# A change to a kernel

A Trainium2 kernel in raw Bass. Each change is traced through the code before it is run; then its result is given, and at the end why.

## The inputs

From the reference program:

~~~python
D_MODEL = 1024
BATCH = 1
SEQ = 256
DEPTH = 2
N_MIXERS = 3
D_PLE = 256
NORM_EPS = 1e-6
Q_BLOCK = 128
NEG_INF = -1e30
MLA_HEADS = 16
MLA_Q_RANK = 384
MLA_KV_RANK = 256
MLA_NOPE = 64
MLA_ROPE = 32
MLA_V = 64
ROPE_THETA = 10000.0
DIL_PATTERNS = ((128, 1), (512, 4), (2048, 16))
DIL_GROUPS = len(DIL_PATTERNS)
DIL_HEADS = 16
DIL_HEAD_DIM = 64
REL_BUCKETS = 32
REL_MAX_DIST = 2048
FOX_HEADS = 16
FOX_HEAD_DIM = 64
D_FF = -(-8 * D_MODEL // (3 * 256)) * 256
HEAD_DIM = 64
N_MIX_HEADS = D_MODEL // HEAD_DIM
CONV_WIDTH = D_MODEL // 4
CONV_GROUPS = CONV_WIDTH // HEAD_DIM
RET_HEADS = (N_MIX_HEADS - CONV_GROUPS) // 2
MOBA_HEADS = N_MIX_HEADS - CONV_GROUPS - RET_HEADS
RET_WIDTH = RET_HEADS * HEAD_DIM
MOBA_WIDTH = MOBA_HEADS * HEAD_DIM
IN_COLS = 4 * RET_WIDTH + 3 * MOBA_WIDTH + 3 * CONV_WIDTH
CONV_K = 3
RET_CHUNK = 128
MOBA_BLOCK = 256
MOBA_TOPK = 3
MOBA_Q_CHUNK = 16
REL_MAX_DIST_2 = 128
ROPE_BASE = 10000.0
DN_ALPHA = (2.0 * DEPTH) ** 0.25
def setup_inputs(seed=0):
    out = dict(first_inputs(seed))
    for name, value in second_inputs(seed + 1).items():
        if name != "x":
            out[name + "_2"] = value
    return out
def setup_inputs(seed=0):
    import zlib
    import numpy as np
    out = dict(_drawn_inputs(seed))
    spreads = {}
    factors = {'rel_bias_2': 4.709}
    for name, (base, spread) in spreads.items():
        noise = np.random.default_rng([zlib.crc32(name.encode()), seed]).standard_normal(out[name].shape)
        drawn = base * np.exp(spread * noise) if base else spread * noise
        out[name] = jnp.asarray(drawn.astype(out[name].dtype))
    for name, factor in factors.items():
        out[name] = (out[name] * factor).astype(out[name].dtype)
    return out
~~~

## The kernel

This version passes the check below. Parts that the changes do not touch are left out, as marked.

~~~python
from contextlib import ExitStack, contextmanager
import math
import numpy as np
import concourse.bass as bass
from concourse import mybir
F32 = mybir.dt.float32
F32R = mybir.dt.float32r
I32 = mybir.dt.int32
BF16 = mybir.dt.bfloat16
ALU = mybir.AluOpType
ACT = mybir.ActivationFunctionType
AX = mybir.AxisListType
P = 128
SEQ = 256
TB = SEQ // P
D = 1024
KT = D // P
D_FF = 2816
FT = D_FF // P
BANK = 512
W = 2048
SLOTS = 6
GROUP = 6
LEAD = 4
HOLD = 3
LANES = 3
MLA_Q, MLA_KV, NOPE, ROPE, MLA_V = 384, 256, 64, 32, 64
MLA_A = MLA_Q + MLA_KV + ROPE
MLA_HD = NOPE + ROPE
MLA_GROUP = 4
MLA_STEPS = 16 // MLA_GROUP
DIL = ((128, 1), (512, 4), (2048, 16))
NG = len(DIL)
PAIRS = 8
HD = 64
RH = 6
RW = RH * HD
BUCKETS = 32
CAUSAL_W = P + 2 * P
SPAN = 3 * P
NEG = -1e30
RMS_EPS, LN_EPS = 1e-6, 1e-5
# ... lines 43 to 45 left out
PROJ_N, FFN_OUT_N = KT // 2, FT // 2
# ... lines 47 to 62 left out
PIECES = tuple((0, kt * BANK, BANK, kt) for kt in range(4)) + tuple((1, kt * BANK, BANK, kt) for kt in range(4)) + (
    (2, 0, 4 * (MLA_A - BANK), 0), (2, 4 * (MLA_A - BANK), 4 * (MLA_A - BANK), 4))
# ... lines 65 to 70 stand in the diff
C_L2 = C_TAIL1 + TAIL1
C_L3 = C_L2 + len(MIX2_WIDTHS) + TAIL2
FIRST = (C_TAIL0, C_TAIL1, C_L2 + len(MIX2_WIDTHS), C_L3 + len(MIX2_WIDTHS))
C_WO = FIRST
C_IN = tuple(c + PROJ_N for c in FIRST)
C_OUT = tuple(c + FT for c in C_IN)
# ... lines 77 to 90 stand in the diff
Y_AT = {("wo", 0): (3, 5), ("wo", 1): (0, 3), ("out", 0): (0, 4), ("out", 1): (0, 4), ("out", 2): (0, 4), ("out", 3): (0, 4)}
PAIRS_AT = ((4, 5), (6, 7), (2, 3))
# ... lines 93 to 100 left out
D_TILE = (0, 1, 0)
# ... lines 102 to 108 stand in the diff
def turn_at(t):
    return TURN_AT.get(t, (4, 5, 6, 7))
# ... lines 111 to 117 stand in the diff
    return {"wo": lambda: C_WO[l] + PROJ_N, "out": lambda: C_OUT[l] + FFN_OUT_N, "proj": lambda: C_PROJ[l] + 1}[name]() - 1
def rows_before(t):
# ... lines 120 to 126 stand in the diff
    bias_tiles = nc.dram_tensor("bias_tiles", [heads_all, P, 2 * P], F32, kind="Internal").ap()
    ctx = ExitStack()
    with ctx:
        def sb(name, shape, dt=F32, at=ctx):
            return at.enter_context(nc.sbuf_tensor(name, shape, dt))
        def sem(name):
            return ctx.enter_context(nc.semaphore(name))
        with ExitStack() as part:
            raw = sb("raw", [P, SLOTS, W], F32, part)
        w_lo = sb("w_lo", [P, SLOTS, W], F32R)
        w_hi = sb("w_hi", [P, SLOTS, W], F32R)
        h = sb("h", [P, TB, D])
        t1 = sb("t1", [P, TB, D])
        xt_both = sb("xt_both", [P, 2, KT, SEQ], F32R)
        xt_hi, xt_lo = xt_both[:, 0], xt_both[:, 1]
        ot_hi = sb("ot_hi", [P, KT, SEQ], F32R)
        ot_lo = sb("ot_lo", [P, KT, SEQ], F32R)
        p_raw = sb("p_raw", [P, 2, 2, SEQ])
        gbuf = sb("gbuf", [P, 2, D])
        ident = sb("ident", [P, P])
        mask = sb("mask", [P, CAUSAL_W])
        gains = sb("gains", [P, len(GAINED), KT])
        fconv = sb("fconv", [P, 2, FT, 3])
        mconv = sb("mconv", [P, 2, 2, 3])
        rcos = sb("rcos", [P, TB, HD // 2])
        rsin = sb("rsin", [P, TB, HD // 2])
        pos_i = sb("pos_i", [P, TB], I32)
        pos_f = sb("pos_f", [P, TB])
        inv_f = sb("inv_f", [P, ROPE // 2])
        cos_p = sb("cos_p", [P, TB, ROPE // 2])
        sin_p = sb("sin_p", [P, TB, ROPE // 2])
        stat = sb("stat", [P, 3 * TB])
        bn6 = sb("bn6", [P, TB, 2, 6])
        mv = sb("mv", [P, TB, 2])
        var = sb("var", [P, 2 * RH])
        rstd = sb("rstd", [P, 2 * RH])
        newton = sb("newton", [P, 2 * RH])
        nhalf = sb("nhalf", [P, 2 * RH])
# ... lines 165 to 172 left out
        preset = sb("preset", [P, 5])
        with ExitStack() as part:
            ht_hi = sb("ht_hi", [P, FT, SEQ], F32R, part)
            ht_lo = sb("ht_lo", [P, FT, SEQ], F32R, part)
            rb_ffn = sb("rb_ffn", [P, SEQ], F32, part)
# ... lines 178 to 184 stand in the diff
            rtmp = sb("rtmp", [P, 4, TB, MLA_GROUP, ROPE // 2], F32, part)
# ... lines 186 to 201 left out
        with ExitStack() as part:
# ... lines 203 to 206 left out
            mqk = sb("mqk", [P, RH // 2, 2, SEQ], F32, part)
# ... lines 208 to 213 stand in the diff
        cv = lanes[:, :, :, :].rearrange("p a l t -> p (a l t)")[:, 0:4 * SEQ].rearrange("p (b f t) -> p b f t", b=2, f=2)
        def by_head(a, k):
            return a.rearrange("p (h k) -> p h k", k=k)
        psum = ctx.enter_context(nc.psum_tensor("psum", [P, 8, BANK], F32))
        flat = psum[:, :, :].rearrange("p b n -> p (b n)")
        logits = psum[:, 2:2 + RH, 0:CAUSAL_W]
        near, far = slice(0, P), slice(P, CAUSAL_W)
        ret_stats = psum[:, 2, RW:RW + 6 * RH].rearrange("p (k n) -> p k n", n=2 * RH)
# ... lines 222 to 227 stand in the diff
        landed = [sem(f"landed{s}") for s in range(SLOTS)]
        piece_in = [sem(f"piece{k}_in") for k in range(len(PIECES))]
        piece_hi = sem("piece_hi")
        piece_lo = sem("piece_lo")
        a0_ready = sem("a0_ready")
        hi_split = sem("hi_split")
        lo_split = sem("lo_split")
        chunk_used = sem("chunk_used")
# ... lines 236 to 241 stand in the diff
        bias_src_in = sem("bias_src_in")
        table_set = sem("table_set")
        bias_made = sem("bias_made")
        brow_out = sem("brow_out")
# ... lines 246 to 256 left out
        r_ready = sem("r_ready")
        r_turned = sem("r_turned")
        ra_ready = sem("ra_ready")
        turned = sem("turned")
        turned_hi = sem("turned_hi")
        xt_ready = sem("xt_ready")
        squared = sem("squared")
        h_squared = sem("h_squared")
# ... lines 265 to 269 left out
# ... lines 270 to 276 stand in the diff
# ... lines 277 to 337 left out
        def _(sp):
            def load_x(tb):
                sp.dma_start(h[:, tb, :], x[tb * P:(tb + 1) * P, :]).then_inc(x_in[tb], 16)
            def stream(name, i, u, c):
                width = STAGE_WIDTHS[name][u]
                off = sum(STAGE_WIDTHS[name][:u])
                if c >= SLOTS:
                    sp.wait_ge(chunk_used, c - SLOTS + 1)
                src = weights[name][i, :, off:off + width]
                sp.dma_start(raw[:, c % SLOTS, 0:width], src).then_inc(landed[c % SLOTS], 16)
# ... lines 348 to 370 stand in the diff
                    for u in range(len(widths)):
                        if c == C_ROWS:
                            sp.wait_ge(brow_out, NG + 1)
                            for g in range(NG + 1):
# ... lines 375 to 381 stand in the diff
                    cols = slice(half * BANK, (half + 1) * BANK)
                    sp.wait_ge(rows_ready, rows_of(len(TURN_TILES), tb, half))
                    sp.dma_start(out[tb * P:(tb + 1) * P, cols], h[:, tb, cols]).then_inc(stored, 16)
            sp.wait_ge(stored, 16 * 2 * TB)
        @block.gpsimd
        def _(pool):
            for k, (c, at, n, _) in enumerate(PIECES):
                cols = slice(at, at + n)
# ... lines 390 to 397 stand in the diff
        @block.tensor
        def _(pe):
            def mm(dst, lhsT, rhs, start, stop):
                return nc.tensor.matmul(dst, lhsT, rhs, start=start, stop=stop)
            def split_x(dst, x_hi, x_lo, hi, lo, start, stop):
                mm(dst, x_hi, hi, start, False)
                mm(dst, x_hi, lo, False, False)
                return mm(dst, x_lo, hi, False, stop)
# ... lines 406 to 409 left out
            def chunk(c, cols):
                if c >= C_MLA:
                    pe.wait_ge(lo_split, c + 1 - C_MLA)
                s = c % SLOTS
                n = W // cols
# ... lines 415 to 421 stand in the diff
                for tb in range(TB):
                    tok = slice(tb * P, (tb + 1) * P)
# ... lines 424 to 427 left out
                ins.then_inc(chunk_used, 1)
# ... lines 429 to 560 left out
            def turn_tiles(t, tb, src, wait=False):
                for k, (b, bank, kts) in enumerate(turn_parts(t, tb)):
                    if wait:
                        pe.wait_ge(rows_ready, rows_of(t, tb, k))
                    for n, kt in enumerate(kts):
                        ins = nc.tensor.transpose(psum[:, bank, n * P:(n + 1) * P], src[:, tb, kt * P:(kt + 1) * P], ident[:, :])
                    ins.then_inc(turned, 1)
            def turn_r(count, t):
                pe.wait_ge(r_ready, count)
                for tb in range(TB):
                    ins = mm(psum[:, R_AT[t], tb * P:(tb + 1) * P], rstd[:, tb:tb + 1].to_broadcast([P, P]), ident[:, :], True, True)
                ins.then_inc(r_turned, 1)
            xt = (xt_hi, xt_lo)
            def ffn(l):
                t = T_FFN[l]
                held = BEGUN[t]
                def hidden_tile(u, second=lambda: None):
# ... lines 578 to 580 left out
# ... lines 581 to 587 stand in the diff
# ... lines 588 to 600 left out
            def ple(l, t, then):
# ... lines 602 to 610 left out
                proj = chunk(C_PROJ[l], D)
                wide_block(0, 0, *proj, 1, ot, proj_at).then_inc(y0_ready, 1)
# ... lines 613 to 659 stand in the diff
# ... lines 660 to 698 left out
            def mla_sum(step, bank_free):
# ... lines 700 to 707 left out
                for hh in range(MLA_GROUP):
# ... lines 709 to 712 left out
                    mm(psum[rows, 7, off + P:off + SEQ], v_rows[:, step % 2, 0, hh, :], probT0[:, far, :], True, False)
                    ins = mm(psum[rows, 7, off + P:off + SEQ], v_rows[:, step % 2, 1, hh, :], probT0[:, far + 1, :], False, True)
# ... lines 715 to 722 stand in the diff
            mla_turn(1)
            mla_sum(0, lambda: pe.wait_ge(brow_out, NG + 1))
# ... lines 725 to 818 left out
            def d_step(pair):
# ... lines 820 to 826 left out
                for n in range(3):
# ... lines 828 to 834 stand in the diff
# ... lines 835 to 837 left out
            last = PAIRS - 1
            d_scores(last, 1)
            pe.wait_ge(d_ready, 2)
            pe.wait_ge(d_maxed, 4 * last + 1)
# ... lines 842 to 954 left out
        def _(act):
# ... lines 956 to 965 left out
            def turn_hi_block(t, dst, tb):
                tok = slice(tb * P, (tb + 1) * P)
                for b, at, kts in turn_parts(t, tb):
                    act.wait_ge(turned, BANKS_BEFORE[t] + b + 1)
                    for n, kt in enumerate(kts):
                        src = psum[:, at, n * P:(n + 1) * P]
                        if t in GAINED:
                            ins = nc.scalar.activation(dst[:, kt, tok], src, ACT.Copy, scale=table_of(gains, GAINED, t, kt))
                    if t not in GAINED:
                        ins = nc.scalar.activation(dst[:, kts.start:kts.stop, tok],
                                                   psum[:, at, 0:len(kts) * P].rearrange("p (k t) -> p k t", t=P), ACT.Copy)
                    ins.then_inc(turned_hi, 1)
# ... lines 978 to 980 left out
            def h_squares(tb):
                squares(tb, h[:, tb, :], 2 * TB + tb).then_inc(h_squared, 1)
# ... lines 983 to 1016 left out
            def ffn(l):
# ... lines 1018 to 1022 left out
                for u in range(FT):
                    if u >= held:
                        k = (u - held) % LANES
                        first = PAIRS_AT[k][0]
                        act.wait_ge(chunk_used, C_IN[l] + u + 1)
                        nc.scalar.activation(rest[:, k], psum[:, first:first + 2, SEQ:2 * SEQ], ACT.Copy).then_inc(rest_ready, 1)
# ... lines 1029 to 1031 left out
                    if u == 0:
# ... lines 1033 to 1038 stand in the diff
                for m in range(1, FFN_OUT_N - 1):
                    ahead(C_OUT[l] + m, LEAD)
                last = C_OUT[l] + FFN_OUT_N - 1
# ... lines 1042 to 1062 left out
            def hi_piece(count=1):
                for k in range(pieces[0], pieces[0] + count):
                    c, at, n, _ = PIECES[k]
# ... lines 1066 to 1113 stand in the diff
                if at == 0:
                    ahead(c)
                    act.wait_ge(ra_ready, 1)
# ... lines 1117 to 1158 left out
            def mla_pT(step):
                act.wait_ge(p_turned, step + 1)
                nc.scalar.activation(probT0[:, :, :].rearrange("p j q -> p (j q)"), flat[:, 0:3 * BANK],
                                     ACT.Copy).then_inc(pt_ready, 1)
            def mla_out(step):
                act.wait_ge(o_scaled, step + 1)
                nc.scalar.activation(ot_hi[:, bass.ds(2 * step, 2), :].rearrange("p j t -> p (j t)"), psum[:, 7, :],
# ... lines 1166 to 1173 stand in the diff
            mla_pT(0)
# ... lines 1175 to 1264 left out
            for u in range(6):
# ... lines 1266 to 1272 stand in the diff
            last = PAIRS - 1
# ... lines 1274 to 1354 left out
        def _(dve):
            v = nc.vector
            steps = [0, None, 0]
            def step(ins):
                steps[0] += 1
                ins.then_inc(dve_step, 1)
                dve.wait_ge(dve_step, steps[0] if steps[1] is None else steps[0] + steps[1] * steps[2])
# ... lines 1362 to 1370 left out
            def rsqrt_begin(rounds):
                for a, y, half, w in rounds:
                    v.tensor_scalar(half, a, -0.5, None, ALU.mult)
                    ins = v.tensor_scalar(w.bitcast(I32), a.bitcast(I32), 1, None, ALU.logical_shift_right)
                step(ins)
                for a, y, half, w in rounds:
                    ins = v.tensor_scalar(y.bitcast(I32), w.bitcast(I32), -1, 0x5F3759DF, ALU.mult, ALU.add)
                return ins
# ... lines 1379 to 1390 left out
            def rsqrt_of(src, eps):
                rounds = [of_col(k) for k in src]
                for k in src:
                    ins = v.tensor_scalar(var[:, k:k + 1], src[k], eps, None, ALU.add)
                step(ins)
# ... lines 1396 to 1402 stand in the diff
            def rms_r():
                rms_rs[0] += 1
                dve.wait_ge(h_squared, TB * rms_rs[0])
                rsqrt_of({k: stat[:, 2 * TB + k:2 * TB + k + 1] for k in range(TB)}, RMS_EPS).then_inc(r_ready, 1)
# ... lines 1407 to 1436 left out
            def turn_lo_block(t, hi, lo, tb, hi_here=False):
                tok = slice(tb * P, (tb + 1) * P)
                for b, at, kts in turn_parts(t, tb):
                    if hi_here:
                        dve.wait_ge(turned, BANKS_BEFORE[t] + b + 1)
                        for n, kt in enumerate(kts):
                            ins = v.tensor_scalar(hi[:, kt, tok], psum[:, at, n * P:(n + 1) * P],
                                                  table_of(gains, GAINED, t, kt), None, ALU.mult)
                        ins.then_inc(turned_hi, 1)
                    dve.wait_ge(turned_hi, BANKS_BEFORE[t] + b + 1)
                    tiles = lambda a: a[:, kts.start:kts.stop, tok]
                    wide = lambda a: a[:, 0:len(kts) * P].rearrange("p (k t) -> p k t", t=P)
                    if t in GAINED:
                        for n, kt in enumerate(kts):
                            ins = v.scalar_tensor_tensor(lo[:, kt, tok], psum[:, at, n * P:(n + 1) * P],
                                                         table_of(gains, GAINED, t, kt),
                                                         hi[:, kt, tok].bitcast(F32), ALU.mult, ALU.subtract)
                    else:
                        ins = v.tensor_tensor(tiles(lo), wide(psum[:, at, :]), tiles(hi).bitcast(F32), ALU.subtract)
                    ins.then_inc(xt_ready, 1)
            def turn_lo(t, hi, lo):
                for tb in range(TB):
                    turn_lo_block(t, hi, lo, tb)
            def ffn(l):
                t = T_FFN[l]
                held = BEGUN[t]
                def tile(u, i):
# ... lines 1464 to 1490 left out
                    v.tensor_tensor(lo, up, hi.bitcast(F32), ALU.subtract).then_inc(hidden_ready, 1)
                full = PAIRED[l] // LANES
# ... lines 1493 to 1497 left out
# ... lines 1498 to 1503 stand in the diff
                for tb in range(TB):
# ... lines 1505 to 1507 left out
                    for half in range(2):
                        cols = slice(half * BANK, (half + 1) * BANK)
# ... lines 1510 to 1512 left out
            def layer_norm(y, load, t=None):
                for tb in range(TB):
# ... lines 1515 to 1533 left out
                    for half in range(2):
                        cols = slice(half * BANK, (half + 1) * BANK)
                        v.scalar_tensor_tensor(h[:, tb, cols], rows[:, cols], rstd[:, tb:tb + 1], gbuf[:, 1, cols],
                                               ALU.mult, ALU.add).then_inc(rows_ready, 1)
                    if t is not None:
                        turn_lo_block(t, xt_hi, xt_lo, tb)
            def rotate(x1, x2, cos, sin, tmp):
# ... lines 1541 to 1543 left out
# ... lines 1544 to 1555 stand in the diff
            c3 = float(np.float32(two_pi - c1 - c2))
# ... lines 1557 to 1568 left out
# ... lines 1569 to 1590 stand in the diff
# ... lines 1591 to 1597 left out
            def mla_kT(at, bank=5):
                dve.wait_ge(k_turned, at + 1)
                v.tensor_copy(kT[:, :, :].rearrange("p h t -> p (h t)"),
                              flat[0:MLA_HD, bank * BANK:(bank + 2) * BANK]).then_inc(k_ready, 1)
# ... lines 1602 to 1607 stand in the diff
                                                msk.unsqueeze(1).to_broadcast([P, MLA_GROUP, k]), ALU.mult, ALU.add))
# ... lines 1609 to 1696 left out
            rms_r()
            r_rows(rb_ffn, 3, T_FFN1)
# ... lines 1699 to 1704 stand in the diff
# ... lines 1705 to 1777 left out
                v.tensor_tensor(ot_lo[:, 3:6, :].rearrange("p j t -> p (j t)"), flat[:, 4 * BANK:4 * BANK + 3 * SEQ],
                                ot_hi[:, 3:6, :].rearrange("p j t -> p (j t)").bitcast(F32), ALU.subtract).then_inc(m_ready, 1)
# ... lines 1780 to 1782 left out
# ... lines 1783 to 1789 stand in the diff
# ... lines 1790 to 1807 left out
    causal = np.concatenate([tri, np.zeros((P, P), np.float32), tri], axis=1)
# ... lines 1809 to 1811 left out
    decay = (np.concatenate([far[:, :, 0:P], far], axis=2) * HD ** -0.5).astype(np.float32)
# ... lines 1813 to 1824 left out
def pad(chunk, width=W):
    full = np.zeros((P, width), chunk.dtype)
# ... lines 1827 to 1830 left out
def paired(w, n, left, right, step=P):
    return [tile(w, range(0, KT), np.r_[left + j * step:left + j * step + P, right + j * step:right + j * step + P])
            for j in range(n)]
def begun(w, twos, n, left, right, step=P):
    out = []
    for j in range(0, 2 * twos, 2):
        cols = np.concatenate([np.arange(at + u * step, at + u * step + P) for u in (j, j + 1) for at in (left, right)])
# ... lines 1838 to 1850 left out
    out["w_mla_heads"] = [[tile(uq, range(0, 3), slice(i * nq, (i + 1) * nq)),
                           tile(uk, range(0, 2), slice(i * nk, (i + 1) * nk)),
                           tile(uv, range(0, 2), slice(i * nk, (i + 1) * nk))] for i in range(MLA_STEPS)]
# ... lines 1854 to 1858 left out
    steps = []
    for i in range(PAIRS):
        at = lambda g, kind: (3 * g + kind) * D + i * P
# ... lines 1862 to 1876 left out
def kernel(**inputs):
# ... lines 1878 to 1883 left out
    c_gain = np.concatenate([feat(a["mla_q_norm"][0]), feat(a["mla_kv_norm"][0]), ones[:, 0:3]], axis=1)
    by_turn = {T_MLA: feat(norm_g[0, 0]), T_MLA_C: c_gain, T_FFN0: feat(norm_g[0, 2]),
# ... lines 1886 to 1891 stand in the diff
    arrays["gain_rows"] = np.stack([norm_g[0, 1], norm_g[0, 3], norm_g[1, 1], norm_g[1, 3]] + [
# ... lines 1893 to 1905 left out
    build(nc, weights=streams, out=out, **aps)
    got = run_bass_kernel_spmd(nc, [{**arrays, **weights}], core_ids=[0])
    return got.results[0]["out"].reshape(1, SEQ, D)
~~~

## The check

Each version is built for the chip and then run in the instruction-level simulator with its race detector on. The run must end, and the outputs must be finite and agree with the reference within bounds. A version can fail by a data race, a semaphore race, a deadlock, NaN or inf, wrong values, a read of memory that it has not written, or a refusal by the build. The simulator fills memory that was never written with NaN and refuses most reads of bytes that still belong to an earlier tile.

## Change 1, to the kernel above

~~~diff
--- before.py
+++ after.py
@@ -65,6 +65,7 @@
 C_MLA = 3
 C_ROWS = C_MLA + 3 + SLOTS
 K_FIRST_AT = 1
+WARM = 12
 C_TAIL0 = C_MLA + MLA_STEPS * 3
 C_DIL = C_TAIL0 + TAIL1
 C_TAIL1 = C_DIL + PAIRS * 6
@@ -77,14 +78,15 @@
 C_GATE = tuple(c + FFN_OUT_N for c in C_OUT[:2])
 C_PROJ = tuple(c + PROJ_N for c in C_GATE)
 C_MIX = (C_MLA_A, C_DIL, C_L2, C_L3)
-TURN_TILES = (8, 5, 8, 8, 8, 8, 8, 8, 3, 8, 8, 3, 8)
+TURN_TILES = (0, 5, 8, 8, 8, 8, 8, 8, 3, 8, 8, 3, 8)
 (T_MLA, T_MLA_C, T_FFN0, T_PLE0, T_DIL, T_FFN1, T_PLE1,
  T_MIX2, T_RET2, T_FFN2, T_MIX3, T_RET3, T_FFN3) = range(len(TURN_TILES))
 T_FFN = (T_FFN0, T_FFN1, T_FFN2, T_FFN3)
-TURN_HALVES = tuple((n + 3) // 4 for n in TURN_TILES)
+C_PARTS = (range(0, 1), range(1, 3), range(3, 5))
+TURN_HALVES = tuple(len(C_PARTS) if t == T_MLA_C else (n + 3) // 4 for t, n in enumerate(TURN_TILES))
 TURN_BANKS = tuple(TB * n for n in TURN_HALVES)
 BANKS_BEFORE = tuple(sum(TURN_BANKS[:t]) for t in range(len(TURN_TILES)))
-TURN_AT = {T_MLA_C: (0, 1, 2, 7), T_PLE0: (2, 3, 6, 7), T_FFN0: (7, 0, 1, 2), T_DIL: (0, 1, 2, 3), T_FFN1: (5, 6, 7, 2),
+TURN_AT = {T_MLA_C: (0, 1, 7, 2, 5, 6), T_PLE0: (2, 3, 6, 7), T_FFN0: (7, 0, 1, 2), T_DIL: (0, 1, 2, 3), T_FFN1: (5, 6, 7, 2),
            T_PLE1: (2, 3, 6, 7), T_MIX3: (2, 3, 6, 7), T_MIX2: (0, 1, 2, 3),
            T_FFN2: (4, 5, 2, 3), T_FFN3: (4, 5, 2, 3),
            T_RET2: (6, 7), T_RET3: (6, 7)}
@@ -102,7 +104,7 @@
 PAIRED = tuple(FT - BEGUN[t] for t in T_FFN)
 FIRST_OF = {T_FFN0: C_IN[0], T_DIL: C_DIL, T_FFN1: C_IN[1], T_FFN2: C_IN[2], T_FFN3: C_IN[3]}
 R_AT = {T_FFN0: 7, T_DIL: 5, T_FFN1: 7}
-BIAS_AT = ((5, 0), (6, 0), (7, 0), (7, 32))
+BIAS_AT = ((7, 0), (7, 32), (7, 64), (7, 96))
 GAINED = (T_MLA, T_MLA_C, T_FFN0, T_DIL, T_FFN1)
 YS = (("wo", 0), ("out", 0), ("proj", 0), ("wo", 1), ("out", 1), ("proj", 1), ("wo", 2), ("out", 2), ("wo", 3), ("out", 3))
 LN_YS = YS[6:]
@@ -111,7 +113,7 @@
 def turn_parts(t, tb):
     for k in range(TURN_HALVES[t]):
         b = tb * TURN_HALVES[t] + k
-        yield b, turn_at(t)[b], range(4 * k, min(4 * k + 4, TURN_TILES[t]))
+        yield b, turn_at(t)[b], C_PARTS[k] if t == T_MLA_C else range(4 * k, min(4 * k + 4, TURN_TILES[t]))
 def y_at(name, l):
     return Y_AT.get((name, l), (0, 2))
 def y_chunk(name, l):
@@ -120,7 +122,7 @@
     return 2 * TB * sum(u not in (T_RET2, T_RET3) for u in range(T_FFN0, t))
 def rows_of(t, tb, half):
     return rows_before(t) + 2 * tb + half + 1
-def build(nc, x, pT, positions, inv_freq, gain_fm, gain_rows, onehot, rel_table, rel_table_2, causal, decay,
+def build(nc, x, xT, pT, positions, inv_freq, gain_fm, gain_rows, onehot, rel_table, rel_table_2, causal, decay,
           ret_cos, ret_sin, ffn_conv, mix_conv, identity, weights, out):
     heads_all = NG * 16 + RH
     bias_rows = nc.dram_tensor("bias_rows", [heads_all, SPAN], F32, kind="Internal").ap()
@@ -178,7 +180,7 @@
             rest = sb("rest", [P, LANES, 2, SEQ], F32, part)
         with ExitStack() as part:
             oneh = sb("oneh", [BUCKETS + 1, NG + 1, SPAN], F32, part)
-            brow = sb("brow", [32 + RH, NG + 1, SPAN], F32, part)
+            brow = sb("brow", [96 + RH, NG + 1, SPAN], F32, part)
             ang = sb("ang", [P, 3, TB, ROPE // 2], F32, part)
             a_rows = sb("a_rows", [P, TB, MLA_A], F32, part)
             k_rot = sb("k_rot", [P, TB, ROPE], F32, part)
@@ -208,6 +210,7 @@
             mvr = sb("mvr", [P, TB, RH, HD], F32, part)
             mbias = sb("mbias", [P, RH, CAUSAL_W], F32, part)
         probT2 = mbias[:, :, :].rearrange("p h k -> p (h k)").rearrange("p (j q) -> p j q", q=P)
+        x_cols = t1[:, :, :].rearrange("p b f -> p (b f)").rearrange("p (k t) -> p k t", t=SEQ)
         first_rows = t1[:, :, :].rearrange("p b f -> p (b f)").rearrange("p (k b f) -> p k b f", b=TB, f=BANK)
         gate, conv = lanes[:, 0], lanes[:, 1]
         d_rest = lanes[:, :, :, :].rearrange("p a l t -> p (a l t)").rearrange("p (u h t) -> p u h t", h=2, t=SEQ)
@@ -222,6 +225,7 @@
         def y_rows(y, tb):
             return flat[:, y_at(*y)[tb] * BANK:y_at(*y)[tb] * BANK + D]
         staging = (gate, conv)
+        warm = ot_hi[:, 0:2, :].rearrange("p k t -> p (k t)")
         unused = [s.rearrange("p a t -> p (a t)").bitcast(BF16)[:, 0:D] for s in staging]
         def table_of(tab, turns, t, kt):
             return tab[:, turns.index(t), kt:kt + 1]
@@ -236,6 +240,16 @@
         const_in = sem("const_in")
         p_in = sem("p_in")
         x_in = [sem(f"x{tb}_in") for tb in range(TB)]
+        xT_in = [sem(f"xT{k}_in") for k in range(KT // 2)]
+        x_hi_ready = sem("x_hi_ready")
+        x_lo_ready = sem("x_lo_ready")
+        warm_set = sem("warm_set")
+        a0_copied = sem("a0_copied")
+        a1_copied = sem("a1_copied")
+        r0_ready = sem("r0_ready")
+        pool_step = sem("pool_step")
+        ang_in = sem("ang_in")
+        mask_in = sem("mask_in")
         ident_in = sem("ident_in")
         gains_in = sem("gains_in")
         g_in = [sem("g0_in"), sem("g1_in")]
@@ -270,7 +284,6 @@
         gate0_ready = sem("gate0_ready")
         p_hi_ready = sem("p_hi_ready")
         p_ready = sem("p_ready")
-        a_copied = sem("a_copied")
         ang_ready = sem("ang_ready")
         sincos = sem("sincos")
         q_copied = sem("q_copied")
@@ -348,23 +361,26 @@
             def load_piece(k):
                 c, at, n, _ = PIECES[k]
                 sp.dma_start(raw[:, c, at:at + n], weights["w_mla_a"][0, :, c * W + at:c * W + at + n]).then_inc(piece_in[k], 16)
-            load_x(0)
+            sp.dma_start(gains[:, :, :], gain_fm).then_inc(gains_in, 16)
+            for k in range(KT // 2):
+                sp.dma_start(x_cols[:, 2 * k:2 * k + 2, :], xT[:, 2 * k:2 * k + 2, :]).then_inc(xT_in[k], 16)
+                load_piece(2 * k)
+                load_piece(2 * k + 1)
+            for k in range(KT, len(PIECES)):
+                load_piece(k)
             sp.dma_start(ident[:, :], identity).then_inc(ident_in, 16)
-            sp.dma_start(gains[:, :, :], gain_fm).then_inc(gains_in, 16)
-            load_piece(0)
-            load_piece(1)
-            load_x(1)
-            for k in range(2, len(PIECES)):
-                load_piece(k)
-            for dst, src in ((inv_f[:, :], inv_freq), (pos_i[:, :], positions), (mask[:, :], causal),
-                             (fconv[:, :, :, :], ffn_conv), (mconv[:, :, :, :], mix_conv),
-                             (rcos[:, :, :], ret_cos), (rsin[:, :, :], ret_sin)):
-                sp.dma_start(dst, src).then_inc(const_in, 16)
-            sp.dma_start(p_raw[:, :, :, :], pT).then_inc(p_in, 16)
+            for tb in range(TB):
+                load_x(tb)
+            sp.dma_start(inv_f[:, :], inv_freq).then_inc(ang_in, 16)
+            sp.dma_start(pos_i[:, :], positions).then_inc(ang_in, 16)
+            stream("w_mla_heads", 0, 0, C_MLA)
             sp.dma_start(oneh[:, :, :], onehot).then_inc(bias_src_in, 16)
             sp.wait_ge(table_set, 1)
             sp.dma_start(table[0:BUCKETS, 0:NG * 16], rel_table).then_inc(bias_src_in, 16)
             sp.dma_start(table[0:BUCKETS, NG * 16:], rel_table_2).then_inc(bias_src_in, 16)
+            stream("w_mla_heads", 0, 1, C_MLA + 1)
+            stream("w_mla_heads", 0, 2, C_MLA + 2)
+            sp.dma_start(mask[:, :], causal).then_inc(mask_in, 16)
             c = C_MLA
             for name, n, widths in STAGES[1:]:
                 for i in range(n):
@@ -375,7 +391,13 @@
                                 rows = 16 if g < NG else RH
                                 at = BIAS_AT[g][1]
                                 sp.dma_start(bias_rows[16 * g:16 * g + rows, :], brow[at:at + rows, g, :]).then_inc(rows_stored, 16)
-                        stream(name, i, u, c)
+                        if c >= C_MLA + 3:
+                            stream(name, i, u, c)
+                        if c == C_ROWS - 1:
+                            for dst, src in ((fconv[:, :, :, :], ffn_conv), (mconv[:, :, :, :], mix_conv),
+                                             (rcos[:, :, :], ret_cos), (rsin[:, :, :], ret_sin)):
+                                sp.dma_start(dst, src).then_inc(const_in, 16)
+                            sp.dma_start(p_raw[:, :, :, :], pT).then_inc(p_in, 16)
                         c += 1
             for tb in range(TB):
                 for half in range(2):
@@ -390,8 +412,35 @@
                 pool.wait_ge(piece_hi, k + 1)
                 nc.gpsimd.tensor_tensor(w_lo[:, c, cols], raw[:, c, cols], w_hi[:, c, cols].bitcast(F32),
                                         ALU.subtract).then_inc(piece_lo, 1)
+            steps = [0]
+            def step(ins):
+                steps[0] += 1
+                ins.then_inc(pool_step, 1)
+                pool.wait_ge(pool_step, steps[0])
+            def inner_norms():
+                g = nc.gpsimd
+                a, y, half, w = [k[:, 4:4 + 2 * TB] for k in (var, rstd, nhalf, newton)]
+                eps = newton[:, 8:8 + TB]
+                pool.wait_ge(r0_ready, 1)
+                pool.wait_ge(squared, 2)
+                step(g.tensor_scalar(eps, var[:, 8:8 + TB], RMS_EPS, None, ALU.mult))
+                for k in range(2):
+                    ins = g.tensor_tensor(a[:, k * TB:(k + 1) * TB], eps, stat[:, k * TB:(k + 1) * TB], ALU.add)
+                step(ins)
+                g.tensor_scalar(half, a, -0.5, None, ALU.mult)
+                step(g.tensor_scalar(y.bitcast(I32), a.bitcast(I32), -0.5, 0x5F3759DF, ALU.mult, ALU.add))
+                for n in range(3):
+                    step(g.tensor_tensor(w, y, y, ALU.mult))
+                    step(g.tensor_tensor(w, w, half, ALU.mult))
+                    step(g.tensor_scalar(w, w, 1.5, None, ALU.add))
+                    ins = g.tensor_tensor(y, w, y, ALU.mult)
+                    if n < 2:
+                        step(ins)
+                ins.then_inc(ra_ready, 1)
             for c in range(C_MLA, CHUNKS):
                 s, width = c % SLOTS, WIDTHS[c]
+                if c == C_MLA + 3:
+                    inner_norms()
                 pool.wait_ge(hi_split, c + 1 - C_MLA)
                 nc.gpsimd.tensor_tensor(w_lo[:, s, 0:width], raw[:, s, 0:width], w_hi[:, s, 0:width].bitcast(F32),
                                         ALU.subtract).then_inc(lo_split, 1)
@@ -415,7 +464,9 @@
                 return (w_hi[:, s, 0:n * cols].rearrange("p (k n) -> p k n", n=cols),
                         w_lo[:, s, 0:n * cols].rearrange("p (k n) -> p k n", n=cols))
             def arrive(t, tb, kt):
-                if t is not None and kt % 4 == 0:
+                if t == T_MLA_C and kt in (0, 1):
+                    pe.wait_ge(xt_ready, BANKS_BEFORE[t] + tb * TURN_HALVES[t] + kt + 1)
+                elif t not in (None, T_MLA_C) and kt % 4 == 0:
                     pe.wait_ge(xt_ready, BANKS_BEFORE[t] + tb * TURN_HALVES[t] + kt // 4 + 1)
             def rows_product(c, cols, kts, lhs, banks, first, last, t=None):
                 hi, lo = chunk(c, cols)
@@ -581,7 +632,7 @@
                     paired_product(C_IN[l] + u, PAIRS_AT[k % LANES], second)
                 def then(turn_last):
                     if l < 2:
-                        turn_r((2, 4)[l], t)
+                        turn_r((1, 3)[l], t)
                     hidden_tile(held, turn_last)
                 begin_tiles(t, C_IN[l], then)
                 for u in range(held + 1, FT):
@@ -613,47 +664,55 @@
                 wide_block(1, 3, *gate3, PROJ_N, xt, gate_at).then_inc(chunk_used, 1)
                 turn_block(then, 0)
                 wide_block(1, 0, *proj, 1, ot, proj_at).then_inc(chunk_used, 1)
-            def piece(k):
-                return lambda kt: pe.wait_ge(piece_lo, 1 + max(p for p, (c, _, _, first) in enumerate(PIECES) if c == k and first <= kt))
-            def a_product(c, cols, kts, at, first, last):
-                hi, lo = chunk(c, cols)
-                arrived = piece(c)
+            def a_first(kt):
+                pe.wait_ge(x_lo_ready, kt + 1)
+                pe.wait_ge(piece_hi, kt + 1)
+                c, at, n, _ = PIECES[kt]
+                cols, start, stop = slice(at, at + n), kt == 0, kt == KT - 1
+                hi, lo = w_hi[:, c, cols], w_lo[:, c, cols]
                 for tb in range(TB):
                     tok = slice(tb * P, (tb + 1) * P)
-                    for j, kt in enumerate(kts):
-                        arrived(j)
-                        arrive(T_MLA, tb, kt)
-                        ins = split_x(psum[:, at[tb], 0:cols], xt_hi[:, kt, tok], xt_lo[:, kt, tok], hi[:, j, :], lo[:, j, :],
-                                      first and j == 0, last and j == len(kts) - 1)
-                    if tb == 0 and c == 2:
+                    mm(psum[:, 2 * tb, :], xt_hi[:, kt, tok], hi, start, False)
+                    mm(psum[:, 2 * tb, :], xt_lo[:, kt, tok], hi, False, False)
+                pe.wait_ge(piece_lo, kt + 1)
+                for tb in range(TB):
+                    ins = mm(psum[:, 2 * tb, :], xt_hi[:, kt, tb * P:(tb + 1) * P], lo, False, stop)
+                if kt % 4 == 3:
+                    ins.then_inc(chunk_used, 1)
+            def a_rest():
+                n = MLA_A - BANK
+                hi, lo = chunk(2, n)
+                for tb in range(TB):
+                    tok = slice(tb * P, (tb + 1) * P)
+                    for kt in range(KT):
+                        if tb == 0 and kt % 4 == 0:
+                            pe.wait_ge(piece_lo, KT + kt // 4 + 1)
+                        ins = split_x(psum[:, 2 * tb + 1, 0:n], xt_hi[:, kt, tok], xt_lo[:, kt, tok], hi[:, kt, :], lo[:, kt, :],
+                                      kt == 0, kt == KT - 1)
+                    if tb == 0:
                         ins.then_inc(a0_ready, 1)
                 ins.then_inc(chunk_used, 1)
+            pe.wait_ge(warm_set, 1)
+            for _ in range(WARM):
+                mm(psum[:, 3, :], warm[:, 0:P], warm, True, True)
+            for kt in range(KT):
+                a_first(kt)
+            a_rest()
             pe.wait_ge(ident_in, 16)
-            for tb in range(TB):
-                pe.wait_ge(x_in[tb], 16)
-                turn_tiles(T_MLA, tb, h)
-            for half in range(2):
-                a_product(half, BANK, range(4 * half, 4 * half + 4), (0, 2), half == 0, half == 1)
-            a_product(2, MLA_A - BANK, range(KT), (1, 3), True, True)
             def bias(g):
                 n, (bank, at) = 16 if g < NG else RH, BIAS_AT[g]
                 mm(psum[at:at + n, bank, 0:SPAN], table[:, 16 * g:16 * g + n], oneh[:, g, :], True, True).then_inc(bias_made, 1)
-            pe.wait_ge(a_copied, 1)
+            pe.wait_ge(a0_copied, 1)
             turn_tiles(T_MLA_C, 0, a_rows)
-            pe.wait_ge(bias_src_in, 48)
-            bias(0)
-            bias(1)
-            pe.wait_ge(a_copied, TB)
+            pe.wait_ge(a1_copied, 1)
             turn_tiles(T_MLA_C, 1, a_rows)
             gq, gk = MLA_GROUP * MLA_HD, MLA_GROUP * NOPE
             def mla_gemm(at, t=None):
                 c = C_MLA + 3 * at
                 rows_product(c, gq, range(3), xt, [psum[:, 3, 0:gq], psum[:, 4, 0:gq]], True, True, t)
                 if t is not None:
-                    arrive(t, 1, 4)
+                    pe.wait_ge(xt_ready, BANKS_BEFORE[t] + TURN_BANKS[t])
                 kv = (xt_hi[:, 3:5, :], xt_lo[:, 3:5, :])
-                if t is not None:
-                    pe.wait_ge(brow_out, 2)
                 rows_product(c + 1, gk, range(2), kv, [psum[:, 5, 0:gk], psum[:, 5, gk:2 * gk]], True, True)
                 rows_product(c + 2, gk, range(2), kv, [psum[:, 6, 0:gk], psum[:, 6, gk:2 * gk]], True, True)
             def turn_heads(rows, at):
@@ -715,8 +774,9 @@
                 ins.then_inc(o_summed, 1)
             mla_gemm(0, T_MLA_C)
             mla_turn_first()
-            bias(2)
-            bias(3)
+            pe.wait_ge(bias_src_in, 48)
+            for g in range(NG + 1):
+                bias(g)
             mla_scores(0, True)
             mla_gemm(1)
             mla_probs(0)
@@ -828,7 +888,7 @@
                     d_values(n, nxt)
                 d_values_sum(pair, par)
             def then(turn_last):
-                turn_r(3, T_DIL)
+                turn_r(2, T_DIL)
                 d_tiles(2, 0, turn_last)
             begin_tiles(T_DIL, C_DIL, then)
             for n in range(3):
@@ -1033,6 +1093,7 @@
                         copy_rows(T_FFN[l], 1, [1])
                     ahead(C_IN[l] + u + 1, LEAD)
                 if l < 2:
+                    act.wait_ge(p_in, 16)
                     nc.scalar.activation(ot_hi[:, 0:2, :], p_raw[:, l], ACT.Copy).then_inc(p_hi_ready, 1)
                 else:
                     load_norm(2 * (l - 2) + 1)
@@ -1066,48 +1127,44 @@
                     act.wait_ge(piece_in[k], 16)
                     nc.scalar.activation(w_hi[:, c, at:at + n], raw[:, c, at:at + n], ACT.Copy).then_inc(piece_hi, 1)
                 pieces[0] += count
-            act.wait_ge(x_in[0], 16)
-            h_squares(0)
-            hi_piece()
+            act.wait_ge(warm_set, 1)
+            nc.scalar.activation(preset[:, 4:5], warm[:, 0:1].bitcast(F32), ACT.Copy)
             act.wait_ge(gains_in, 16)
-            turn_hi_block(T_MLA, xt_hi, 0)
-            hi_piece()
-            act.wait_ge(x_in[1], 16)
-            h_squares(1)
-            hi_piece(8)
+            for kt in range(KT):
+                if kt % 2 == 0:
+                    act.wait_ge(xT_in[kt // 2], 16)
+                nc.scalar.activation(xt_hi[:, kt, :], x_cols[:, kt, :], ACT.Copy,
+                                     scale=table_of(gains, GAINED, T_MLA, kt)).then_inc(x_hi_ready, 1)
+                hi_piece()
+            hi_piece(2)
+            for tb in range(TB):
+                act.wait_ge(x_in[tb], 16)
+                h_squares(tb)
             ahead(C_MLA)
             load_gain(0, 0)
             load_gain(1, 1)
             ahead(C_MLA, 2)
             def a_squares(tb):
-                act.wait_ge(a_copied, tb + 1)
                 nc.scalar.activation(unused[tb][:, 0:MLA_Q], a_rows[:, tb, 0:MLA_Q], ACT.Square, scale=MLA_Q ** -0.5,
                                      accum_out=stat[:, tb:tb + 1])
                 nc.scalar.activation(unused[tb][:, MLA_Q:MLA_Q + MLA_KV], a_rows[:, tb, MLA_Q:MLA_Q + MLA_KV],
                                      ACT.Square, scale=MLA_KV ** -0.5,
                                      accum_out=stat[:, TB + tb:TB + tb + 1]).then_inc(squared, 1)
+            act.wait_ge(a0_ready, 1)
+            nc.scalar.activation(a_rows[:, 0, :], flat[:, 0:MLA_A], ACT.Copy).then_inc(a0_copied, 1)
             act.wait_ge(ang_ready, 1)
             nc.scalar.activation(sin_p[:, :, :], ang[:, 0], ACT.Sin)
             nc.scalar.activation(cos_p[:, :, :], ang[:, 1], ACT.Sin).then_inc(sincos, 1)
-            act.wait_ge(r_ready, 1)
-            for tb in range(TB):
-                if tb == 0:
-                    act.wait_ge(a0_ready, 1)
-                else:
-                    act.wait_ge(chunk_used, 3)
-                nc.scalar.activation(a_rows[:, tb, :], flat[:, 2 * tb * BANK:2 * tb * BANK + MLA_A], ACT.Copy,
-                                     scale=rstd[:, tb:tb + 1]).then_inc(a_copied, 1)
-                if tb == 0:
-                    a_squares(0)
-            for tb in range(TB):
-                turn_hi_block(T_MLA_C, xt_hi, tb)
+            act.wait_ge(a0_copied, 1)
+            a_squares(0)
+            turn_hi_block(T_MLA_C, xt_hi, 0)
+            act.wait_ge(a1_copied, 1)
             a_squares(1)
+            turn_hi_block(T_MLA_C, xt_hi, 1)
             def bias_copy(g):
                 n, (bank, at) = 16 if g < NG else RH, BIAS_AT[g]
                 act.wait_ge(bias_made, g + 1)
                 nc.scalar.activation(brow[at:at + n, g, :], psum[at:at + n, bank, 0:SPAN], ACT.Copy).then_inc(brow_out, 1)
-            bias_copy(0)
-            bias_copy(1)
             gq, gk = MLA_GROUP * MLA_HD, MLA_GROUP * NOPE
             def mla_heads(at):
                 c = C_MLA + 3 * at
@@ -1166,8 +1223,8 @@
                                      ACT.Copy).then_inc(o_hi, 1)
             mla_heads(0)
             mla_qT(0)
-            bias_copy(2)
-            bias_copy(3)
+            for g in range(NG + 1):
+                bias_copy(g)
             ahead(C_MLA + 2)
             nc.scalar.activation(unused[0][:, 0:1], ident[:, 0:1], ACT.Exp)
             mla_heads(1)
@@ -1266,7 +1323,7 @@
                 d_chunk(u, 0)
                 if u == 2:
                     d_rest_copy(2, 0)
-            act.wait_ge(r_ready, 3)
+            act.wait_ge(r_ready, 2)
             d_copy(0)
             for pair in range(PAIRS - 1):
                 d_step(pair)
@@ -1396,7 +1453,7 @@
                 step(rsqrt_begin(rounds))
                 return rsqrt_end(rounds)
             squares = [0]
-            rms_rs = [0]
+            rms_rs = [1]
             def sums_ready():
                 squares[0] += 1
                 dve.wait_ge(squared, squares[0])
@@ -1498,6 +1555,7 @@
                 for u in range(held + full * LANES, FT):
                     tile(u, None)
                 if l < 2:
+                    dve.wait_ge(p_in, 16)
                     dve.wait_ge(p_hi_ready, l + 1)
                     v.tensor_tensor(ot_lo[:, 0:2, :], p_raw[:, l], ot_hi[:, 0:2, :].bitcast(F32), ALU.subtract).then_inc(p_ready, 1)
             def ple(l, then):
@@ -1544,12 +1602,17 @@
                 step(v.tensor_tensor(tmp[3], x1, sin, ALU.mult))
                 v.tensor_tensor(x1, tmp[0], tmp[1], ALU.subtract)
                 return v.tensor_tensor(x2, tmp[2], tmp[3], ALU.add)
+            v.memset(warm.bitcast(F32), 0.0).then_inc(warm_set, 1)
             v.memset(table[:, :], 1.0).then_inc(table_set, 1)
             dve.wait_ge(gains_in, 16)
-            turn_lo_block(T_MLA, xt_hi, xt_lo, 0)
-            turn_lo_block(T_MLA, xt_hi, xt_lo, 1, True)
-            rms_r()
-            dve.wait_ge(const_in, 16 * CONSTS)
+            for kt in range(KT):
+                if kt % 2 == 0:
+                    dve.wait_ge(xT_in[kt // 2], 16)
+                full = psum[:, 4 + kt % 4, kt // 4 * SEQ:kt // 4 * SEQ + SEQ]
+                step(v.tensor_scalar(full, x_cols[:, kt, :], table_of(gains, GAINED, T_MLA, kt), None, ALU.mult))
+                dve.wait_ge(x_hi_ready, kt + 1)
+                v.tensor_tensor(xt_lo[:, kt, :], full, xt_hi[:, kt, :].bitcast(F32), ALU.subtract).then_inc(x_lo_ready, 1)
+            dve.wait_ge(ang_in, 32)
             two_pi = 2 * math.pi
             c1 = 6.28125
             c2 = float(np.float32(np.round((two_pi - c1) * 2 ** 20) / 2 ** 20))
@@ -1569,22 +1632,29 @@
             step(v.tensor_scalar(ang[:, 2], kept, -1.0, None, ALU.mult))
             step(v.tensor_tensor(size, kept, ang[:, 2], ALU.max))
             v.tensor_scalar(ang[:, 1], size, -1.0, math.pi / 2, ALU.mult, ALU.add).then_inc(ang_ready, 1)
-            turn_lo(T_MLA_C, xt_hi, xt_lo)
-            sums_ready()
-            sums_ready()
-            a, y, half, w = [k[:, 4:4 + 2 * TB] for k in (var, rstd, nhalf, newton)]
-            step(v.tensor_scalar(a, stat[:, 0:2 * TB], RMS_EPS, None, ALU.add))
-            step(rsqrt_begin([(a, y, half, w)]))
+            e_r, r_r, half_r, w_r = [k[:, 8:8 + TB] for k in (var, rstd, nhalf, newton)]
+            dve.wait_ge(h_squared, TB)
+            step(v.tensor_scalar(e_r, stat[:, 2 * TB:3 * TB], RMS_EPS, None, ALU.add))
+            step(rsqrt_begin([(e_r, r_r, half_r, w_r)]))
             for n in range(3):
-                step(v.tensor_tensor(w, y, y, ALU.mult))
-                step(v.tensor_tensor(w, w, half, ALU.mult))
-                ins = v.scalar_tensor_tensor(y, w, 1.5, y, ALU.add, ALU.mult)
+                step(v.tensor_tensor(w_r, r_r, r_r, ALU.mult))
+                step(v.tensor_tensor(w_r, w_r, half_r, ALU.mult))
+                ins = v.scalar_tensor_tensor(r_r, w_r, 1.5, r_r, ALU.add, ALU.mult)
                 if n < 2:
                     step(ins)
-            ins.then_inc(ra_ready, 1)
+            ins.then_inc(r0_ready, 1)
+            dve.wait_ge(chunk_used, 3)
+            v.tensor_copy(a_rows[:, 1, :], flat[:, 2 * BANK:2 * BANK + MLA_A]).then_inc(a1_copied, 1)
+            turn_lo(T_MLA_C, xt_hi, xt_lo)
+            squares[0] = 2
+            dve.wait_ge(r0_ready, 1)
+            dve.wait_ge(a0_copied, 1)
+            dve.wait_ge(a1_copied, 1)
             dve.wait_ge(sincos, 1)
             half = ROPE // 2
-            step(v.tensor_copy(k_rot[:, :, :], a_rows[:, :, MLA_Q + MLA_KV:]))
+            for tb in range(TB):
+                ins = v.tensor_scalar(k_rot[:, tb, :], a_rows[:, tb, MLA_Q + MLA_KV:], rstd[:, 8 + tb:9 + tb], None, ALU.mult)
+            step(ins)
             step(rotate(k_rot[:, :, 0:half], k_rot[:, :, half:], cos_p[:, :, :], sin_p[:, :, :],
                         [rtmp[:, k, :, 0, :] for k in range(4)]))
             v.tensor_copy(k_rows[:, :, :, NOPE:], k_rot[:, :, :].unsqueeze(2).to_broadcast([P, TB, MLA_GROUP, ROPE])).then_inc(k_roped, 1)
@@ -1602,6 +1672,7 @@
             def mla_softmax(at):
                 parts = ((near4, psum[:, 0, :], mask[:, 0:P], P), (far4, flat[:, BANK:3 * BANK], mask[:, P:], SEQ))
                 of = lambda tile, qb: tile[:, qb * MLA_GROUP:(qb + 1) * MLA_GROUP]
+                dve.wait_ge(mask_in, 16)
                 for qb, (part, src, msk, k) in enumerate(parts):
                     dve.wait_ge(scored, 2 * at + qb + 1)
                     step(v.scalar_tensor_tensor(by_head(prob0[:, part], k), by_head(src, k), MLA_HD ** -0.5,
@@ -1699,6 +1770,7 @@
             ffn(1)
             add_rms_y(("out", 1), 1, 2, T_PLE1)
             ple(1, T_MIX2)
+            dve.wait_ge(const_in, 16 * CONSTS)
             for l in (2, 3):
                 n = l - 2
                 c = C_MIX[l]
@@ -1783,7 +1855,7 @@
                 layer_norm(("out", l), 4 + 2 * n, T_MIX3 if l == 2 else None)
 STAGE_WIDTHS = {name: ws for name, _, ws in STAGES}
 WIDTHS = [w for _, n, ws in STAGES for _ in range(n) for w in ws]
-CONSTS = 7
+CONSTS = 4
 def bucket_rows():
     d = (2 * P - 1 - np.arange(SPAN)).astype(np.int64)
     rows = np.zeros((BUCKETS + 1, NG + 1, SPAN), np.float32)
@@ -1886,6 +1958,7 @@
                T_DIL: feat(norm_g[1, 0]), T_FFN1: feat(norm_g[1, 2])}
     arrays = constants()
     arrays["x"] = a["x"][0]
+    arrays["xT"] = np.ascontiguousarray(a["x"][0].T.reshape(KT, P, SEQ).transpose(1, 0, 2))
     arrays["pT"] = np.ascontiguousarray(a["p"][:, 0].transpose(0, 2, 1).reshape(2, 2, P, SEQ).transpose(2, 0, 1, 3))
     arrays["positions"] = np.ascontiguousarray(a["positions"][0].reshape(TB, P).T)
     arrays["gain_fm"] = np.stack([by_turn[t] for t in GAINED], axis=1)
~~~

### Trace

1. Hunks in order.
- `WARM`, `TURN_TILES[0]` 8→0, `C_PARTS`, and six banks for T_MLA_C. `BIAS_AT` becomes bank 7 at partitions 0/32/64/96, and `brow` has 102 rows.
- `xT` input, `x_cols` alias of `t1`, `warm` alias of `ot_hi`, new semaphores, `a_copied` gone.
- SP load order changes. Pool gains `inner_norms`. PE gains warm matmuls, `a_first` and `a_rest`, and the biases move.
- ACT builds `xt_hi` from `x_cols`. `a_rows` is now unscaled, with block 0 copied by ACT and block 1 by DVE.
- DVE computes `xt_lo` and the input rstd in columns 8:10. `rms_rs` starts at 1, `CONSTS` is 4, the wait on `const_in` moves, and waits on `p_in` and `mask_in` are added.

2. Turn counts. TURN_HALVES is 0 for T_MLA and 3 for T_MLA_C, so TURN_BANKS is 0, 6 and BANKS_BEFORE[1] is 0. `turn_parts(T_MLA_C, 1)` gives b=3,4,5 on banks 2, 5, 6 with tiles {0}, {1,2}, {3,4}. PE, ACT and DVE use the same generator, so `turned`, `turned_hi` and `xt_ready` each rise by 6. `arrive` waits for 1 and 2 in block 0 and for 4 and 5 in block 1. Tile 2 belongs to the part waited for at kt=1. The kv tiles are covered by the wait for BANKS_BEFORE + 6. Later turns use the recomputed prefix.

3. Splitting x. `x_cols` has 8×256 columns, exactly `t1`'s 2048. Pair k is waited for through its own `xT_in[k]` by both ACT and DVE. For kt=0 DVE writes x·g to bank 4, columns 0:256, steps, waits for `x_hi_ready` 1 and subtracts. For kt=7 it uses bank 7, columns 256:512. These are fp32 VectorE writes to PSUM, each with one PSUM input on the read back, so they are legal. Could PE or ACT touch banks 4 to 7 then? PE uses banks 3, 0, 2 and 1 until `a_rest` ends, and it has waited for `x_lo_ready` 8 before any turn into banks 7, 5 or 6. No collision.

4. First product. Piece kt belongs to chunk kt//4 at column 512·(kt%4). Banks 0 and 2 each open with start at kt=0, and the only stop is the `lo` matmul at kt=7. All three split terms are present. Their hi reads follow `piece_hi` kt+1 and the lo read follows `piece_lo` kt+1. `chunk_used` becomes 1 and 2 at kt=3 and kt=7. `a_rest` waits for `piece_lo` 9 and 10, puts rows in banks 1 and 3, and brings `chunk_used` to 3. The warm matmuls wrote bank 3 earlier on PE itself, and the Trainium skill's TensorE page has matmuls completing in program order. The later start overwrites them.

5. Warm operand. DVE memsets all 512 columns before `warm_set`; PE and ACT wait for it. Is a bitcast fp32 memset acceptable as an F32R operand? Zero needs no rounding, and the Trainium skill does not say that the producer must round. This is a residual build risk. `preset[:, 4:5]` is inside shape [P,5]; its other users are left out.

6. Copies. ACT copies banks 0 and 1 after `a0_ready` while PE fills bank 3, which is a different bank. DVE copies banks 2 and 3 after `chunk_used` 3. PE turns block 0 into 0, 1, 7 after `a0_copied`, and block 1 into 2, 5, 6 after `a1_copied`. Overwriting `xt_hi` and `xt_lo` needs `turned`, which PE raises only after `a_rest`. `mla_gemm(0)` takes banks 3 and 4 (bank 3 evacuated, bank 4 idle), then 5 and 6 after all six `xt_ready`. The dropped `brow_out` 2 wait guarded biases that no longer sit there.

7. Norm algebra. With raw rows u and r = rsqrt(m+eps), the old value was r·u·rsqrt(r²·mean(u²)+eps), equal to u·rsqrt(mean(u²)+eps·(m+eps)). Pool computes eps·`var[:, 8:10]`, where DVE left m+eps, and adds `stat` 0:2 and 2:4. The k rope part has no inner norm and is multiplied by `rstd[:, 8 + tb]`. This matches.

8. Pool hazards. DVE's scratch is columns 8:10. Pool reuses `newton` 8:10 for eps only after `r0_ready`, raised by the DVE instruction that last reads `w_r`; its main work uses 4:8. Widths are 12, so nothing overlaps. `half` carries no increment, but each Q7 core runs its instructions in turn and these operands stay on the same partitions. The step on y therefore completes after `half` on every core. The seed multiplies integer bits by -0.5 and adds the constant: the GPSIMD page has ordinary elementwise work in fp32, giving a seed off by tens of bit units, which three Newton rounds absorb. No operand is in PSUM.

9. Who reads `rstd` 4:8? DVE used to write it and Pool does now. The printed consumer side is ACT's `ra_ready` wait when at == 0. Any DVE use of q after ACT's copy would inherit that order. The body is left out, so nothing is claimed of it.

10. Cycle search. Pool needs `hi_split` 3 before `inner_norms`, and ACT waits for `ra_ready` in `mla_heads(0)`. ACT issues `ahead(C_MLA, 2)` earlier; `ahead`'s body is left out, but an inclusive lead covers chunks 3 to 5. Their loads need at most `table_set`, which DVE raises near its start. Pool's `squared` 2 comes before `mla_heads(0)` on ACT. `r0_ready` needs `h_squared` 2, which ACT issues before waiting for `a0_ready` or `ang_ready`. `ang_in` 32 is the sum of both its loads, issued before SP's `table_set` wait. No printed cycle.

11. SP stream. Chunks 3 to 5 are loaded by hand and skipped in the loop, while c still advances. C_ROWS is 12. At c=11 SP waits for `chunk_used` 6, then loads the constants and p. At 12 it waits for `brow_out` 4, which ACT raises after `mla_qT(0)`, needing only gemm 0. No dependence on chunk 12.

12. Biases. Four 16- or 6-row outputs sit in four quadrants of bank 7, so each start clears only its own quadrant. ACT reading quadrant g while PE writes g+1 is allowed by the PSUM page's bank × quadrant rule. `brow` reaches row 101 of 102, and the SP stores use the same `at`. `mla_sum(0)` reuses bank 7 only after `brow_out` 4.

13. Moved and added waits. `const_in` totals 4·16, waited for before layers 2 and 3. The mask has its own wait in the softmax. `p_in` precedes both p reads. `h` reaches DVE through `x_in`, ACT's squares and `h_squared`. `r_ready` counts are now 1, 2, 3 and match `turn_r(1)`, `turn_r(2)`, `turn_r(3)` and ACT's wait for 2. `squares[0] = 2` keeps later `squared` waits aligned.

14. Weighing. No fault was followed to an end. The riskiest new access is Pool's reuse of `newton`/`var` 8:10, closed by `pool.wait_ge(r0_ready, 1)`. What remains is the F32R memset, the semaphore total, and left-out users of `preset` and `rstd`. The forecast is that the version will pass.

Verdict before the run: it passes the check (chance of passing: 77 in 100).

### Result

The version passed the check.

## Why change 1 passed

A near version failed with a data race:

~~~text
PsumBankConflict: PSUM bank conflict (core 0): DVE READ(psum) and the earlier Activation READ(psum) both use PSUM bank 0, partitions 0-31, and nothing orders them: the earlier instruction is Activation instruction #37 and engine DVE is only synchronized with Activation instructions through #34.
Prior Instruction I-9738 : ACT Activation out=[dt.float32r@xt_both_set+768:[[4096, 128], [1, 128]]] in=[dt.float32@psum_set+384:[[4096, 128], [1, 128]], 0, dt.float32@gains_set+11:[[40, 128], [1, 1]], 0] func=ActivationFunctionType.Copy  update:S[turned_hi]++1
[cut]
~~~

From that version to this one (the hunks that bear on the fault; 8 others are left out):

~~~diff
--- before.py
+++ after.py
@@ -83,8 +83,9 @@
  T_MIX2, T_RET2, T_FFN2, T_MIX3, T_RET3, T_FFN3) = range(len(TURN_TILES))
 T_FFN = (T_FFN0, T_FFN1, T_FFN2, T_FFN3)
-TURN_HALVES = tuple((n + 3) // 4 for n in TURN_TILES)
+C_PARTS = (range(0, 1), range(1, 3), range(3, 5))
+TURN_HALVES = tuple(len(C_PARTS) if t == T_MLA_C else (n + 3) // 4 for t, n in enumerate(TURN_TILES))
 TURN_BANKS = tuple(TB * n for n in TURN_HALVES)
 BANKS_BEFORE = tuple(sum(TURN_BANKS[:t]) for t in range(len(TURN_TILES)))
-TURN_AT = {T_MLA_C: (0, 1, 2, 7), T_PLE0: (2, 3, 6, 7), T_FFN0: (7, 0, 1, 2), T_DIL: (0, 1, 2, 3), T_FFN1: (5, 6, 7, 2),
+TURN_AT = {T_MLA_C: (0, 1, 7, 2, 5, 6), T_PLE0: (2, 3, 6, 7), T_FFN0: (7, 0, 1, 2), T_DIL: (0, 1, 2, 3), T_FFN1: (5, 6, 7, 2),
            T_PLE1: (2, 3, 6, 7), T_MIX3: (2, 3, 6, 7), T_MIX2: (0, 1, 2, 3),
            T_FFN2: (4, 5, 2, 3), T_FFN3: (4, 5, 2, 3),
@@ -113,5 +114,5 @@
     for k in range(TURN_HALVES[t]):
         b = tb * TURN_HALVES[t] + k
-        yield b, turn_at(t)[b], range(4 * k, min(4 * k + 4, TURN_TILES[t]))
+        yield b, turn_at(t)[b], C_PARTS[k] if t == T_MLA_C else range(4 * k, min(4 * k + 4, TURN_TILES[t]))
 def y_at(name, l):
     return Y_AT.get((name, l), (0, 2))
@@ -246,6 +247,4 @@
         a0_copied = sem("a0_copied")
         a1_copied = sem("a1_copied")
-        c_hi_ready = sem("c_hi_ready")
-        c_lo_ready = sem("c_lo_ready")
         r0_ready = sem("r0_ready")
         pool_step = sem("pool_step")
@@ -467,7 +465,7 @@
                         w_lo[:, s, 0:n * cols].rearrange("p (k n) -> p k n", n=cols))
             def arrive(t, tb, kt):
-                if t == T_MLA_C and kt < 3:
-                    pe.wait_ge(c_lo_ready, 3 * tb + kt + 1)
-                elif t is not None and kt % 4 == 0:
+                if t == T_MLA_C and kt in (0, 1):
+                    pe.wait_ge(xt_ready, BANKS_BEFORE[t] + tb * TURN_HALVES[t] + kt + 1)
+                elif t not in (None, T_MLA_C) and kt % 4 == 0:
                     pe.wait_ge(xt_ready, BANKS_BEFORE[t] + tb * TURN_HALVES[t] + kt // 4 + 1)
             def rows_product(c, cols, kts, lhs, banks, first, last, t=None):
@@ -1150,16 +1145,10 @@
             load_gain(1, 1)
             ahead(C_MLA, 2)
-            def a_squares(tb, q, kv):
-                nc.scalar.activation(unused[tb][:, 0:MLA_Q], q, ACT.Square, scale=MLA_Q ** -0.5, accum_out=stat[:, tb:tb + 1])
-                nc.scalar.activation(unused[tb][:, MLA_Q:MLA_Q + MLA_KV], kv, ACT.Square, scale=MLA_KV ** -0.5,
+            def a_squares(tb):
+                nc.scalar.activation(unused[tb][:, 0:MLA_Q], a_rows[:, tb, 0:MLA_Q], ACT.Square, scale=MLA_Q ** -0.5,
+                                     accum_out=stat[:, tb:tb + 1])
+                nc.scalar.activation(unused[tb][:, MLA_Q:MLA_Q + MLA_KV], a_rows[:, tb, MLA_Q:MLA_Q + MLA_KV],
+                                     ACT.Square, scale=MLA_KV ** -0.5,
                                      accum_out=stat[:, TB + tb:TB + tb + 1]).then_inc(squared, 1)
-            def a_tiles(tb):
-                tok = slice(tb * P, (tb + 1) * P)
-                for b, at, kts in turn_parts(T_MLA_C, tb):
-                    act.wait_ge(turned, BANKS_BEFORE[T_MLA_C] + b + 1)
-                    for n, kt in enumerate(kts):
-                        nc.scalar.activation(xt_hi[:, kt, tok], psum[:, at, n * P:(n + 1) * P], ACT.Copy,
-                                             scale=table_of(gains, GAINED, T_MLA_C, kt)).then_inc(
-                                                 turned_hi if kt == kts[-1] else c_hi_ready, 1)
             act.wait_ge(a0_ready, 1)
             nc.scalar.activation(a_rows[:, 0, :], flat[:, 0:MLA_A], ACT.Copy).then_inc(a0_copied, 1)
@@ -1168,14 +1157,13 @@
             nc.scalar.activation(cos_p[:, :, :], ang[:, 1], ACT.Sin).then_inc(sincos, 1)
             act.wait_ge(a0_copied, 1)
-            a_squares(0, a_rows[:, 0, 0:MLA_Q], a_rows[:, 0, MLA_Q:MLA_Q + MLA_KV])
+            a_squares(0)
+            turn_hi_block(T_MLA_C, xt_hi, 0)
             act.wait_ge(a1_copied, 1)
-            a_squares(1, a_rows[:, 1, 0:MLA_Q], a_rows[:, 1, MLA_Q:MLA_Q + MLA_KV])
-            for tb in range(TB):
-                a_tiles(tb)
+            a_squares(1)
+            turn_hi_block(T_MLA_C, xt_hi, 1)
             def bias_copy(g):
                 n, (bank, at) = 16 if g < NG else RH, BIAS_AT[g]
                 act.wait_ge(bias_made, g + 1)
                 nc.scalar.activation(brow[at:at + n, g, :], psum[at:at + n, bank, 0:SPAN], ACT.Copy).then_inc(brow_out, 1)
-            bias_copy(0)
             gq, gk = MLA_GROUP * MLA_HD, MLA_GROUP * NOPE
             def mla_heads(at):
@@ -1236,5 +1224,5 @@
             mla_heads(0)
             mla_qT(0)
-            for g in range(1, NG + 1):
+            for g in range(NG + 1):
                 bias_copy(g)
             ahead(C_MLA + 2)
~~~

The riskiest place is the handover of the turned T_MLA_C banks, which both ACT and DVE read. `turn_hi_block` increments `turned_hi` once, on the last tile of a bank. `turn_lo_block` runs `dve.wait_ge(turned_hi, BANKS_BEFORE[t] + b + 1)` before its first read. DVE therefore enters bank 0 only after ACT has left it, and likewise banks 1, 7, 2, 5 and 6. `C_PARTS` keeps the handover fine-grained by putting tile 0 alone in a bank, and `arrive` waits on `xt_ready` per bank.

The near version put tiles 0 to 3 in bank 0 and released them one by one. ACT raised `c_hi_ready` after each of tiles 0 to 2 and `turned_hi` only after the last tile, and PE waited for `c_lo_ready` at `3 * tb + kt + 1`. DVE's own wait stands in a hunk that is not printed; likely it was on `c_hi_ready`, tile by tile. The ACT read named, at `psum_set+384` with `gains_set+11` and updating `turned_hi`, is tile 3. It is instruction #37, while DVE was synchronized only through #34, likely tile 0. The message does not print the DVE instruction; likely it is the `xt_lo` read of tile 0.

The deciding rule is in the message and on the PSUM page alike: two engines on one bank and quadrant need an order, reads against reads included. The kernel before the change was protected by the same per-bank `turned_hi`.

The trace in hindsight. The forecast was right. Step 2 came nearest: it matched the parts, banks and counts of `turned_hi` and `xt_ready`. It never asked whether ACT and DVE could read one turned bank together, nor quoted the wait that prevents it. Step 14 ranked Pool's reuse of `newton`/`var` 8:10 as the riskiest access; the near run points at the shared banks instead. The pass settles step 5's doubt about the F32R memset for the build and simulator only. Steps 9 and 10 leaned on the left-out bodies of `mla_heads` and `ahead`, and step 5 on unseen users of `preset`; the run showed no fault there. A chip run is not run.

To carry over. When a handover between two engines reading PSUM is made finer than a bank and quadrant, check that the second reader's wait covers the first reader's last access to that bank and quadrant, not just the tile it needs.
